# A change to a kernel

A Trainium2 kernel in raw Bass. Each change is traced through the code before it is run; then its result is given, and at the end why.

## The inputs

From the reference program:

~~~python
D_MODEL = 1024
BATCH = 1
SEQ = 512
DEPTH = 1
N_MEM = 256
A_HEADS = 8
A_HEAD_DIM = 64
A_WIDTH = A_HEADS * A_HEAD_DIM
IDX_HEADS = 8
IDX_DIM = 64
TOPK_MAX = 256
Q_BLOCK = 128
CONV_WIDTH = 512
CONV_K = 3
X_HEADS = 4
X_HEAD_DIM = D_MODEL // X_HEADS
D_FF = 2816
ROPE_THETA = 10000.0
EPS = 1e-6
SPLITS = (A_WIDTH, A_HEAD_DIM, A_HEAD_DIM, IDX_HEADS * IDX_DIM, IDX_DIM, IDX_HEADS,
          CONV_WIDTH, CONV_WIDTH, CONV_WIDTH, D_MODEL, D_MODEL)
IN_WIDTH = (A_WIDTH + 2 * A_HEAD_DIM + IDX_HEADS * IDX_DIM + IDX_DIM + IDX_HEADS
            + 3 * CONV_WIDTH + 2 * D_MODEL)
GRID_W = 64
H_A = 8
QK_NOPE = 64
QK_ROPE = 32
V_DIM_A = 64
Q_LORA = 256
KV_LORA = 128
H_B = 8
KV_B = 2
HD_B = 64
D_FF_2 = 4 * D_MODEL
PLE_DIM = 256
IN_SPLITS = [Q_LORA, KV_LORA + QK_ROPE, H_B * HD_B, KV_B * HD_B, KV_B * HD_B, D_MODEL, D_MODEL]
D_IN = sum(IN_SPLITS)
_drawn_inputs = setup_inputs
def setup_inputs(seed=0):
    out = dict(first_inputs(seed))
    for name, value in second_inputs(seed + 1).items():
        if name != "x":
            out[name + "_2"] = value
    return out
def setup_inputs(seed=0):
    import zlib
    import numpy as np
    out = dict(_drawn_inputs(seed))
    spreads = {}
    factors = {'ffn2_pre_g': 3.014,
     'ffn2_post_g': 4.015,
     'g_mix_2': 7.441,
     'g_qa_2': 8.0,
     'g_kva_2': 8.0,
     'g_qn_2': 8.0,
     'g_kn_2': 8.0,
     'g_ple_2': 200.0,
     'g_mlp_2': 6.025,
     'p_2': 3.69,
     'w_ple_gate_2': 5.183,
     'w_ple_2': 3.689}
    for name, (base, spread) in spreads.items():
        noise = np.random.default_rng([zlib.crc32(name.encode()), seed]).standard_normal(out[name].shape)
        drawn = base * np.exp(spread * noise) if base else spread * noise
        out[name] = __import__('jax').numpy.asarray(drawn.astype(out[name].dtype))
    for name, factor in factors.items():
        out[name] = (out[name] * factor).astype(out[name].dtype)
    return out
~~~

## The kernel

This version passes the check below. Parts that the changes do not touch are left out, as marked.

~~~python
from contextlib import ExitStack
import numpy as np
import concourse.bass as bass
from concourse import mybir
F32 = mybir.dt.float32
F32R = mybir.dt.float32r
I32 = mybir.dt.int32
ALU = mybir.AluOpType
ACT = mybir.ActivationFunctionType
AX = mybir.AxisListType
P = 128
T = 512
TB = T // P
D = 1024
KC = D // P
N_MEM = 256
# ... lines 17 to 21 left out
HEADS = 8
HD = 64
# ... lines 24 to 26 left out
XH, XD = 4, 256
# ... lines 28 to 39 left out
Z_QL, Z_KVL, Z_KPE, Z_QB, Z_KB, Z_VB, Z_GA, Z_GB = 0, 256, 384, 416, 928, 1056, 1184, 2208
# ... lines 41 to 44 left out
CONV_ROW = G_KVA_ROW + 1
G_QN_ROW = CONV_ROW + 3 * 4
G_KN_ROW = G_QN_ROW + 1
GAIN_ROWS = G_KN_ROW + 1
STEPS = [("ffn1_up_a", 2 * FF_A), ("ffn1_down_a", 2 * KC), ("ffn1_up_b", 2 * FF_B), ("ffn1_down_b", KC),
         ("conv", 12), ("merge_conv", 12), ("index", 5), ("values", 1), ("queries", 5), ("gate_a", 8),
# ... lines 51 to 57 stand in the diff
UNITS = 0
for _name, _n in STEPS:
    FIRST[_name] = UNITS
# ... lines 61 to 67 stand in the diff
    def rotation(half):
        m = np.zeros((P, P), np.float32)
# ... lines 70 to 102 left out
        self.scale = sem("norm_scale")
class Norm:
    def __init__(self, before, chunks, copies, expands=1, heads=False):
        self.before, self.chunks, self.copies, self.expands, self.heads = before, chunks, copies, expands, heads
# ... lines 107 to 123 left out
        self.hi = sem(name + "_hi")
        self.lo = sem(name + "_lo")
class Entry:
    def __init__(self, split, n):
        self.hi, self.lo, self.first = split.hi, split.lo, n * KC
class FfnSems:
    def __init__(self, sem):
        self.gate = sem("ffn_gate")
# ... lines 132 to 135 left out
        self.part = sem("ffn_part")
# ... lines 137 to 162 left out
        self.pv = sem("att_pv")
# ... lines 164 to 166 left out
        self.block0, self.half0, self.piece0 = block0, block0 // 2, piece0
def build(nc, dram, out):
# ... lines 169 to 176 left out
    ident, ones, rot32, rot16, after_query, head_sel = (mats[:, n, :] for n in range(6))
    gains = fixed("gains", [P, GAIN_ROWS], F32)
    tab = fixed("rope_tab", [P, 2, T], F32)
    scale = fixed("scale", [P, T], F32)
# ... lines 181 to 191 left out
    xh = fixed("xh", [P, KC, T], F32R)
    mem_squares = nc.alloc_sbuf_tensor_at("mem_squares", [P, D], F32, offset=place[0] + 4 * T * 4)
    xl = fixed("xl", [P, KC, T], F32R)
# ... lines 195 to 199 left out
    def at(name, kib, shape, dt):
        offset = arena + int(kib * K)
        assert offset + int(np.prod(shape[1:])) * 4 <= nc.sbuf_usable_end, name
        return nc.alloc_sbuf_tensor_at(name, shape, dt, offset=offset)
    f = at("f", 0, [P, KC, T], F32)
    squares = at("squares", 80, [P, 2, T], F32)
    wa = at("work_a", 84, [P, 2, T], F32)
    wb = at("work_b", 88, [P, 2, T], F32)
# ... lines 208 to 235 left out
    mg_h = at("mg_h", 16, [P, KC, T], F32R)
    mg_l = at("mg_l", 32, [P, KC, T], F32R)
# ... lines 238 to 247 left out
    go_h = at("go_h", 0, [P, 4, T], F32R)
    go_l = at("go_l", 8, [P, 4, T], F32R)
# ... lines 250 to 255 left out
    g_pt_h = at("g_pt_h", 52, [P, 2, 4, 256], F32R)
    g_pt_l = at("g_pt_l", 60, [P, 2, 4, 256], F32R)
# ... lines 258 to 268 left out
    lv_l = at("lv_l", 47, [P, TB, 192], F32R)
    l_pt_h = at("l_pt_h", 50, [P, 2, 4, 256], F32R)
    l_pt_l = at("l_pt_l", 58, [P, 2, 4, 256], F32R)
    l_x = at("l_x", 66, [P, 4, T], F32)
# ... lines 273 to 278 stand in the diff
    ple = at("ple", 16, [P, KC, T], F32)
    normed = at("normed", 0, [P, KC, T], F32)
    out_rows = at("out_rows", 32, [P, TB, D], F32)
    def mask_of(b):
        lo = b * (b + 1) // 2 * P
        return mask[:, lo:lo + (b + 1) * P]
    def gain(name, k):
        row = GAINS.index(name) * KC + k
# ... lines 287 to 289 left out
    with ExitStack() as ctx:
        def sem(name):
            return ctx.enter_context(nc.semaphore(name))
        bank = [ctx.enter_context(nc.psum_tensor(f"bank{n}", [P, T], F32)) for n in range(8)]
        SPREAD, SUMS = 6, 7
# ... lines 295 to 297 left out
        unit_used = sem("unit_used")
# ... lines 299 to 341 left out
        att = AttentionSems(sem)
        HB = HEADS * TB
        a_main, a_mem = Attention(0, 0), Attention(HB, HEADS)
        a_grp = Attention(HB + XH * TB, HEADS + 4 * XH)
        a_lat = Attention(2 * HB + XH * TB, 2 * HEADS + 4 * XH)
# ... lines 347 to 352 left out
        gx, gx_normed = Rope(sem, "gx"), sem("gx_normed")
        gv_scaled, gv = sem("gv_scaled"), Split(sem, "gv")
# ... lines 355 to 361 stand in the diff
        ml_x, ml_sq, ml_hid = sem("ml_x"), sem("ml_sq"), Split(sem, "ml_hid")
        ml_part, h_mlp = sem("ml_part"), sem("h_mlp")
# ... lines 364 to 368 left out
        def done(u, i=None):
            return u + 2 if i is None else 4 * i + (u + 2)
        @block.sync
        def _(sp):
# ... lines 373 to 379 left out
            def rows(name, c0, width=P, k0=0, nk=KC):
                w = dram[name][0][k0 * P:(k0 + nk) * P]
                return w.rearrange("(k p) c -> p k c", p=P)[:, :, c0:c0 + width]
# ... lines 383 to 385 left out
            def fetch(u, src, width):
                load(u, src, width).then_inc(raw_in[u % RING], 16)
# ... lines 388 to 441 left out
            for n in range(8):
                fetch(FIRST["mem_v"] + n, rows("xattn_w_kv", D + n // 4 * T, T, k0=2 * (n % 4), nk=2), T)
            for m in range(KC):
                fetch(FIRST["x_q"] + m, rows("xattn_w_q", m * P), P)
            for m in range(KC):
                fetch(FIRST["x_out"] + m, rows("xattn_w_o", m * P), P)
            feed_forward("ffn2")
            u = FIRST["grouped"]
            for c in range(4):
                fetch(u + c, rows("w_in_2", Z_QB + c * P), P)
# ... lines 452 to 474 stand in the diff
                j0 = FF2_HALF * "ab".index(half)
# ... lines 476 to 479 left out
            for n in range(2):
                fetch(FIRST["ple"] + n, rows("w_ple_2", n * T, T, nk=2), T)
            for m in range(KC):
                fetch(FIRST["ple_gate"] + m, rows("w_ple_gate_2", m * P), P)
# ... lines 484 to 495 left out
        def _(pe):
            def three(to, a_hi, a_lo, b_hi, b_lo, start, stop):
                pe.matmul(to, a_hi, b_hi, start=start, stop=False, skip_group_check=True)
                pe.matmul(to, a_hi, b_lo, start=False, stop=False, skip_group_check=True)
                return pe.matmul(to, a_lo, b_hi, start=False, stop=stop, skip_group_check=True)
            def unit(u, i=None):
                pe.wait_ge(lo_ready, u + 1 if i is None else 4 * i + (u + 1))
                return wh[:, u % RING, :], wl[:, u % RING, :]
            def columns(u, to, hi, lo, ks, i=None, start=True, stop=True, width=P, at_col=0, use=True, before=None):
                w_h, w_l = unit(u, i)
                for n, k in enumerate(ks):
                    if before is not None:
                        before(k)
                    c = n * width + at_col
                    last = three(to, w_h[:, c:c + P], w_l[:, c:c + P], hi[:, k, :], lo[:, k, :],
                                 start and n == 0, stop and n == len(ks) - 1)
                if use:
                    last.then_inc(unit_used, 1)
            def sum_squares(N, column=0):
                pe.wait_ge(norm.added, N.add0 + N.chunks)
                for b in range(TB):
                    last = pe.matmul(bank[SUMS][:, column + b:column + b + 1], square_sum[:, b * P:(b + 1) * P], ones[:, 0:1],
# ... lines 518 to 579 left out
            def attention(A, blocks, logits, blocks_of_keys, values, exp_reads_psum=True, lead=None):
                lo, hi = blocks
                for n in range(lo, hi + 6):
                    r = A.block0 + n
                    if n < hi:
                        if n >= lo + 3:
                            pe.wait_ge(att.exp if exp_reads_psum else att.top, r - 2)
                        if lead is not None:
                            lead(n)
                        logits(n, bank[n % 3]).then_inc(att.logits, 1)
                    m, r = n - 3, A.block0 + n - 3
                    if lo <= m < hi:
                        pe.wait_ge(att.probs, r + 1)
                        if m >= lo + 2:
                            pe.wait_ge(att.pt.lo, r - 1)
                        for s in range(blocks_of_keys(m)):
                            last = pe.transpose(bank[3 + m % 2][:, s * P:(s + 1) * P],
                                                probs[:, r % 3, s * P:(s + 1) * P], ident)
                        last.then_inc(att.turned, 1)
                    if (n - 6) % 2 == 0 and lo <= n - 6 < hi:
                        g = (n - 6) // 2
                        pe.wait_ge(att.pt.lo, A.block0 + 2 * g + 2)
                        values(g).then_inc(att.pv, 1)
# ... lines 603 to 737 left out
            for n in range(8):
# ... lines 739 to 744 left out
                w_h, w_l = unit(FIRST["mem_v"] + n)
                for kk in range(2):
                    k = 2 * q + kk
                    for b in range(MB):
                        last = three(bank[(4, 0)[c] + b][:], memt_h[:, k, b * P:(b + 1) * P], memt_l[:, k, b * P:(b + 1) * P],
# ... lines 750 to 764 left out
            def mem_logits(n, to):
                head, b = n // TB, n % TB
                q = slice(b * P, (b + 1) * P)
                for k in (2 * head, 2 * head + 1):
                    last = three(to[:, 0:N_MEM], xq_h[:, k, q], xq_l[:, k, q], mk_h[:, k, :], mk_l[:, k, :],
                                 k % 2 == 0, k % 2 == 1)
                return last
            def mem_values(g):
                head, slot = g // 2, (a_mem.half0 + g) % 2
                if g >= 1:
                    pe.wait_ge(att.out.lo, a_mem.piece0 + 2 * g)
                for c in range(2):
                    f0 = head * XD + c * P
                    for s in range(MB):
                        last = three(bank[5 + c][:, 0:256], mv_h[:, s, f0:f0 + P], mv_l[:, s, f0:f0 + P],
                                     x_pt_h[:, slot, s, :], x_pt_l[:, slot, s, :], s == 0, s == MB - 1)
                return last
            pe.wait_ge(xq.lo, KC)
            attention(a_mem, (0, XH * TB), mem_logits, lambda n: MB, mem_values)
            pe.wait_ge(att.out.lo, a_mem.piece0 + 4 * XH)
            out_projection(FIRST["x_out"], xo_full, xh, xl, None)
# ... lines 786 to 788 left out
            def turn_grouped(n):
                if n >= 2:
# ... lines 791 to 796 stand in the diff
                for b in range(TB):
                    to = bank[SUMS][:, 12 * b + 2 * r:12 * b + 2 * r + 2]
                    last = pe.matmul(to, squares[:, c % 2, b * P:(b + 1) * P], head_sel[:, 0:2],
                                     start=r == 0 and b == 0, stop=False, skip_group_check=True)
                last.then_inc(norm.summed, 1)
            entry(x_mix2, n_mix2, FIRST["grouped"])
            for r in (4, 5):
                pe.wait_ge(gx.x, r - 3)
                columns(FIRST["grouped"] + r, bank[r % 4][:], xh, xl, range(KC))
                head_squares(2 * r - 8)
                head_squares(2 * r - 7)
            w_h, w_l = unit(FIRST["grouped"] + 6)
            pe.wait_ge(norm.scale, n_mix2.scale0 + 1)
            for b in range(TB):
                for k in range(KC):
                    last = three(bank[6][:, b * P:(b + 1) * P], xh[:, k, b * P:(b + 1) * P], xl[:, k, b * P:(b + 1) * P],
                                 w_h[:, k * P:(k + 1) * P], w_l[:, k * P:(k + 1) * P], k == 0, k == KC - 1)
            last.then_inc(unit_used, 1)
            head_squares(4)
            head_squares(5)
            for n in range(6):
                if n >= 2:
                    pe.wait_ge(gx_normed, n - 1)
                pe.wait_ge(norm.expand, n_heads.expand0 + n + 1)
# ... lines 821 to 829 stand in the diff
                q, kv = slice(b * P, (b + 1) * P), head // 4
                return three(to[:], gq_h[half, head // 2, q], gq_l[half, head // 2, q],
                             gk_h[half, kv, :], gk_l[half, kv, :], True, True)
            pe.wait_ge(gx.out.lo, 6)
            pe.wait_ge(gv.lo, 4)
# ... lines 835 to 841 stand in the diff
                columns(u + r, bank[r][:], xh, xl, range(KC))
            sum_squares(n_cq)
            spread(n_cq)
            sum_squares(n_ckv, 8)
# ... lines 846 to 852 stand in the diff
                    for k in range(2):
                        w = slice(k * 2 * QW + q * QW, k * 2 * QW + (q + 1) * QW)
                        three(bank[q][0:QW, :], w_h[:, w], w_l[:, w], cq_h[:, k, :], cq_l[:, k, :], k == 0, k == 1)
                kv0 = 4 * QW
                for q in range(2):
                    w = slice(kv0 + q * P, kv0 + (q + 1) * P)
# ... lines 859 to 871 stand in the diff
                return three(to[:], lq_h[0:QW, head % 2, q], lq_l[0:QW, head % 2, q],
                             lk_h[0:QW, head % 2, :], lk_l[0:QW, head % 2, :], True, True)
            pe.wait_ge(l_lat.lo, 3)
            for c in range(4):
# ... lines 876 to 881 left out
                attention(a_lat, (2 * TB * c, 2 * TB * (c + 1)), lat_logits, lambda n: TB,
                          lambda g: paired_values(a_lat, g, lambda n: TB,
                                                  lambda head, s: (lv_h[:, s, :], lv_l[:, s, :]), l_pt_h, l_pt_l,
# ... lines 885 to 919 stand in the diff
                        sum_squares(n_mlp)
                    if opening and q == 1:
                        spread(n_mlp)
            def mlp_down(first, kept, k0, i, opening=False):
                for q in range(RING):
# ... lines 925 to 927 left out
                    columns(first + q, bank[4 + m][:], hid_h, hid_l, range(q % 2 * KC, q % 2 * KC + KC), i,
                            start=q % 2 == 0, stop=q % 2 == 1,
                            before=(lambda k: pe.wait_ge(ml_hid.lo, k0 + k + 1)) if opening and m == 0 else None)
# ... lines 931 to 936 stand in the diff
            with pe.Fori(0, FF2_HALF // RING) as i:
# ... lines 938 to 942 left out
            for n in range(2):
                w_h, w_l = unit(FIRST["ple"] + n)
                for m in range(4):
# ... lines 946 to 951 left out
                    to = bank[m if n == 0 else (4, 5, 0, 1)[m]]
                    for k in range(2):
                        w = slice(k * T + m * P, k * T + (m + 1) * P)
                        last = three(to[:], w_h[:, w], w_l[:, w], pt_h[:, k, :], pt_l[:, k, :], k == 0, k == 1)
# ... lines 956 to 971 left out
            for k in range(KC):
# ... lines 973 to 975 left out
                for b in range(TB):
                    last = pe.transpose(bank[end_bank[k % 4]][:, b * P:(b + 1) * P], normed[:, k, b * P:(b + 1) * P], ident)
                last.then_inc(end_turned, 1)
        @block.scalar
        def _(act):
# ... lines 981 to 990 left out
            def ahead(u, i=None):
                hi(u + LOOKAHEAD, i)
# ... lines 993 to 1007 left out
            def feed_forward(name, S, X, N, NP, updated, first):
                u = FIRST[name + "_up_a"]
                def pair(u, j, i, n, opening=False):
# ... lines 1011 to 1019 left out
                    act.wait_ge(ffn.prod, S.hid0 + j + 1 if i is None else 2 * i + (S.hid0 + j + 1))
                    dst = hid_h[:, n, :] if i is None else hid_h[:, 2 * i + n, :]
                    act.activation(dst, wb[:, c, :], ACT.Copy).then_inc(ffn.hid.hi, 1)
# ... lines 1023 to 1028 left out
                with act.Fori(0, KC // 2) as i:
                    for q in range(RING):
                        ahead(u + q, i)
# ... lines 1032 to 1035 left out
                u = FIRST[name + "_down_b"]
                for m in range(KC):
# ... lines 1038 to 1047 stand in the diff
                            act.wait_ge(att.turned, r - 2)
                        src = source(n)
                        act.activation(probs[:, r % 3, 0:src.shape[1]], src, ACT.Exp, bias=top[:, r % 4:r % 4 + 1],
                                       scale=exp_scale, accum_out=sums[:, r % 4:r % 4 + 1]).then_inc(att.exp, 1)
                    m, r = n - 1, A.block0 + n - 1
                    if lo <= m < hi_:
                        act.wait_ge(att.inv, r + 1)
                        p = probs[:, r % 3, 0:blocks_of_keys(m) * P]
                        act.activation(p, p, ACT.Copy, scale=invs[:, r % 4:r % 4 + 1]).then_inc(att.probs, 1)
                    m, r = n - 3, A.block0 + n - 3
                    if lo <= m < hi_:
                        g = A.half0 + m // 2
                        act.wait_ge(att.turned, r + 1)
                        if g >= 2:
                            act.wait_ge(att.pv, g - 1)
                        w = blocks_of_keys(m)
                        act.activation(p_h[:, g % 2, 0:w, m % 2 * P:(m % 2 + 1) * P],
                                       bank[3 + m % 2][:, 0:w * P].rearrange("p (s q) -> p s q", q=P),
                                       ACT.Copy).then_inc(att.pt.hi, 1)
                    if (n - 7) % 2 == 0 and lo <= n - 7 < hi_:
                        output(A, (n - 7) // 2, outputs)
# ... lines 1069 to 1072 left out
            def paired(o_h):
                def outputs(g):
                    head, half = g // 2, g % 2
                    if head % 2 == 0:
                        return []
                    return [(o_h[:, head // 2, half * 256:(half + 1) * 256], bank[5 + half][:, 0:256])]
                return outputs
# ... lines 1080 to 1157 left out
            for k in range(KC):
                act.wait_ge(mem_turned, k // 2 + 1)
                act.activation(memt_h[:, k, :], bank[k // 2][:, k % 2 * N_MEM:(k % 2 + 1) * N_MEM], ACT.Copy,
                               scale=gain("mem_g", k)).then_inc(memt.hi, 1)
# ... lines 1162 to 1199 left out
            for r in range(6):
# ... lines 1201 to 1205 left out
                else:
                    act.wait_ge(gx.x, r - 1)
                    square(n_heads, r - 2, g_x[:, r - 2, :])
            ahead(FIRST["grouped"] + 6)
            for r in (4, 5):
                act.wait_ge(gx.x, r + 1)
                square(n_heads, r, g_x[:, r, :])
            act.wait_ge(gv_scaled, TB)
# ... lines 1214 to 1227 stand in the diff
                    act.wait_ge(lx, r)
                    N, k = ((n_cq, 0), (n_cq, 1), (n_ckv, 0))[r - 1]
                    square(N, k, l_x[:, r - 1, :])
            for k in range(3):
                act.wait_ge(l_normed, k + 1)
                act.activation((cq_h[:, 0, :], cq_h[:, 1, :], ck_h[:])[k], (wb[:, 0, :], wb[:, 1, :], wa[:, 0, :])[k],
                               ACT.Copy).then_inc(l_lat.hi, 1)
            act.wait_ge(kpe.sum, 1)
            for q in range(2):
# ... lines 1237 to 1243 stand in the diff
                    act.activation(l_q[0:QW, q, :], bank[q][0:QW, :], ACT.Copy).then_inc(lq.x, 1)
                for q in range(2):
# ... lines 1246 to 1272 stand in the diff
                act.wait_ge(h_out, m + 1)
                scaled(x_mlp, "g_mlp_2", m)
# ... lines 1275 to 1281 stand in the diff
                               ACT.Copy).then_inc(ml_hid.hi, 1)
            def mlp_up(u, j0, i):
                for q in range(RING):
                    ahead(u + q, i)
                    mlp_chunk(j0 + q, i, q)
            u = FIRST["mlp_up_a"]
            ahead(u)
            ahead(u + 1)
# ... lines 1290 to 1302 left out
            def leave_mlp(i):
                for q in range(RING):
                    ahead(FIRST["mlp_down_b"] + q, i)
                    if q % 2 == 1:
# ... lines 1307 to 1311 left out
                        if i is None:
                            g, x, to = gains[:, row:row + 1], h[:, m, :], xh[:, m, :]
                        else:
                            g, x, to = gains[:, bass.ds(2 * i + row, 1)], h[:, 2 * i + m, :], xh[:, 2 * i + m, :]
# ... lines 1316 to 1340 left out
        def _(dve):
# ... lines 1342 to 1393 left out
            def feed_forward(name, S, N, NP):
# ... lines 1395 to 1400 left out
                    def at(v):
                        return 2 * i + (S.hid0 + v)
# ... lines 1403 to 1416 left out
                with dve.Fori(0, KC // 2) as i:
                    for m in range(2):
                        dve.wait_ge(unit_used, done(u + 2 * m + 1, i))
                        dve.tensor_copy(f[:, 2 * i + m, :], bank[4 + m][:]).then_inc(ffn.part, 1)
# ... lines 1421 to 1425 left out
                dve.wait_ge(ffn.part, S.out0 + KC)
                for m in range(KC):
                    dve.wait_ge(unit_used, done(u + m))
                    dve.tensor_tensor(f[:, m, :], bank[4 + m % 2][:], f[:, m, :], ALU.add).then_inc(ffn.full, 1)
# ... lines 1430 to 1438 stand in the diff
                        find_top(n, r).then_inc(att.top, 1)
                    m, r = n - 1, A.block0 + n - 1
                    if lo <= m < hi_:
                        c = slice(r % 4, r % 4 + 1)
                        dve.wait_ge(att.exp, r + 1)
                        dve.reciprocal(invs[:, c], sums[:, c]).then_inc(att.inv, 1)
                    m, r = n - 4, A.block0 + n - 4
                    if lo <= m < hi_:
                        w, g = blocks_of_keys(m), A.half0 + m // 2
                        part = (slice(None), g % 2, slice(0, w), slice(m % 2 * P, (m % 2 + 1) * P))
                        dve.wait_ge(att.pt.hi, r + 1)
                        dve.tensor_tensor(p_l[part], bank[3 + m % 2][:, 0:w * P].rearrange("p (s q) -> p s q", q=P),
                                          p_h[part].bitcast(F32), ALU.subtract).then_inc(att.pt.lo, 1)
                    if (n - 7) % 2 == 0 and lo <= n - 7 < hi_:
                        for piece, to, src, top_ in outputs((n - 7) // 2):
                            dve.wait_ge(att.out.hi, A.piece0 + piece + 1)
                            dve.tensor_tensor(to, src, top_.bitcast(F32), ALU.subtract).then_inc(att.out.lo, 1)
            def plain_top(width):
                return lambda n, r: dve.tensor_reduce(top[:, r % 4:r % 4 + 1], bank[n % 3][:, 0:width], AX.X, ALU.max, negate=True)
            def paired(o_h, o_l):
                def outputs(g):
                    head, half = g // 2, g % 2
                    if head % 2 == 0:
                        return []
                    part = (slice(None), head // 2, slice(half * 256, (half + 1) * 256))
                    return [(head // 2 * 2 + half, o_l[part], bank[5 + half][:, 0:256], o_h[part])]
                return outputs
# ... lines 1466 to 1481 left out
            for j in range(4):
                c, b0, s0 = j % 2, 3 * (j % 2), 7 * j
# ... lines 1484 to 1676 left out
            def mem_pieces(g):
                out = []
                for c in range(2):
                    part = (slice(None), g // 2 * 2 + c, slice(g % 2 * 256, (g % 2 + 1) * 256))
# ... lines 1681 to 1699 left out
            for n in range(4):
                kv, par = n // 2, n % 2
                part = (slice(None), kv, slice(None), slice(par * P, par * P + HD))
                dve.wait_ge(gv.hi, n + 1)
                dve.tensor_tensor(gv_l[part], g_v[:, :, kv * HD:(kv + 1) * HD], gv_h[part].bitcast(F32), ALU.subtract).then_inc(gv.lo, 1)
            newton(n_heads, HD, slice(0, 12 * TB))
            dve.wait_ge(tab_in, 32)
            def grouped_sum(n):
                r = GROUPED_ORDER[n]
                dve.wait_ge(gx.rot, n + 1)
                dve.tensor_tensor(g_x[:, r, :], bank[n % 2][:], tab[:, 1, :], ALU.mult).then_inc(gx.sin, 1)
                dve.wait_ge(gx.sin, n + 1)
                dve.tensor_tensor(wb[:, n % 2, :], wb[:, n % 2, :], g_x[:, r, :], ALU.add).then_inc(gx.sum, 1)
            def grouped_lo(n):
                r = GROUPED_ORDER[n]
# ... lines 1715 to 1720 stand in the diff
                dve.tensor_copy(expand[:].rearrange("p b (h c) -> p b h c", c=HD),
                                by_head[:, :, 2 * r:2 * r + 2].unsqueeze(3).to_broadcast([P, TB, 2, HD])).then_inc(norm.expand, 1)
# ... lines 1723 to 1726 left out
                                         bank[4 + n % 2][:], ALU.mult, ALU.mult).then_inc(gx_normed, 1)
# ... lines 1728 to 1738 stand in the diff
                dve.tensor_tensor(l_x[:, r, :], bank[r][:], scale[:], ALU.mult).then_inc(lx, 1)
            dve.wait_ge(unit_used, done(u + 3))
            dve.tensor_tensor(l_x[:, 3, :], bank[3][:], scale[:], ALU.mult).then_inc(kpe.x, 1)
# ... lines 1742 to 1769 left out
            for q in range(2):
                dve.wait_ge(kpe.out.hi, q + 1)
                dve.tensor_tensor(lk_l[NOPE:QW, q, :], wa[NOPE:QW, 1, :], lk_h[NOPE:QW, q, :].bitcast(F32),
                                  ALU.subtract).then_inc(kpe.out.lo, 1)
            zero(lv_h[:, :, HD:P])
            zero(lv_l[:, :, HD:P]).then_inc(v_zero, 1)
            for c in range(4):
                for q in range(2):
                    dve.wait_ge(lq.x, 2 * c + q + 1)
                    dve.tensor_tensor(wb[0:QW, q, :], l_q[0:QW, q, :], tab[0:QW, 0, :], ALU.mult).then_inc(lq.cos, 1)
                for q in range(2):
                    dve.wait_ge(lk.hi, 2 * c + q + 1)
                    dve.tensor_tensor(lk_l[0:NOPE, q, :], bank[2 + q][0:NOPE, :], lk_h[0:NOPE, q, :].bitcast(F32),
                                      ALU.subtract).then_inc(lk.lo, 1)
                for q in range(2):
# ... lines 1785 to 1787 left out
                    dve.wait_ge(lq.sin, 2 * c + q + 1)
                    dve.tensor_tensor(wb[0:QW, q, :], wb[0:QW, q, :], l_q[0:QW, q, :], ALU.add).then_inc(lq.sum, 1)
# ... lines 1790 to 1819 stand in the diff
            remainder(x_mlp, KC - 1, "g_mlp_2")
# ... lines 1821 to 1827 stand in the diff
            def mlp_up(first, j0, i):
                for q in range(RING):
                    c = q % 2
                    dve.wait_ge(unit_used, done(first + q, i))
                    dve.tensor_tensor(wa[:, c, :], bank[q][:], scale[:], ALU.mult).then_inc(ml_x, 1)
                    dve.wait_ge(ml_x, 4 * i + (j0 + q + 1))
                    dve.scalar_tensor_tensor(wb[:, c, :], wa[:, c, :], 0.0, wa[:, c, :], ALU.max, ALU.mult).then_inc(ml_sq, 1)
                    dve.wait_ge(ml_hid.hi, 4 * i + (j0 + q + 1))
                    dve.tensor_tensor(hid_l[:, 4 * i + q, :], wb[:, c, :], hid_h[:, 4 * i + q, :].bitcast(F32),
                                      ALU.subtract).then_inc(ml_hid.lo, 1)
            def mlp_down(first, kept, i, split, opening=False):
                for m in range(2):
                    dve.wait_ge(unit_used, done(first + 2 * m + 1, i))
                    x = h[:, 2 * i + m, :]
                    dve.tensor_tensor(x, bank[4 + m][:], x, ALU.add).then_inc(kept, 1)
# ... lines 1843 to 1891 left out
    columns = np.concatenate([np.ravel(v) for v in vectors]).reshape(GAIN_ROWS, P).T
# ... lines 1893 to 1902 left out
~~~

## The check

Each version is built for the chip and then run in the instruction-level simulator with its race detector on. The run must end, and the outputs must be finite and agree with the reference within bounds. A version can fail by a data race, a semaphore race, a deadlock, NaN or inf, wrong values, a read of memory that it has not written, or a refusal by the build. The simulator fills memory that was never written with NaN and refuses most reads of bytes that still belong to an earlier tile.

## Change 1, to the kernel above

~~~diff
--- before.py
+++ after.py
@@ -51,7 +51,7 @@
          ("attn_out", 4), ("mix_out", 8),
          ("mem_k", 8), ("mem_v", 8), ("x_q", 8), ("x_out", 8),
          ("ffn2_up_a", 2 * FF_A), ("ffn2_down_a", 2 * KC), ("ffn2_up_b", 2 * FF_B), ("ffn2_down_b", KC),
-         ("grouped", 7), ("latent", 4), ("latent_heads", 4), ("merge", 24), ("out", 8),
+         ("grouped", 7), ("gates_a", 6), ("gates_b", 6), ("latent", 4), ("latent_heads", 8), ("merge", 8), ("out", 8),
          ("mlp_up_a", FF2_HALF), ("mlp_down_a", FF2_HALF), ("mlp_up_b", FF2_HALF), ("mlp_down_b", FF2_HALF),
          ("ple", 2), ("ple_gate", 8)]
 FIRST = {}
@@ -61,7 +61,10 @@
     UNITS += _n
 assert UNITS % RING == 0
 TWO_PART = [FIRST["index"] + 4, FIRST["values"], FIRST["queries"] + 4, FIRST["grouped"] + 4, FIRST["grouped"] + 5,
-            *[FIRST["latent_heads"] + c for c in range(4)]]
+            *[FIRST["latent_heads"] + 2 * c for c in range(4)]]
+GATE_STEPS = (2, 7, 12, 17, 22, 27)
+def gate_unit(g):
+    return FIRST["gates_a"] + g if g < 12 else FIRST["latent_heads"] + 2 * (g - 12) + 1
 def shape_constants():
     i = np.arange(P)
     ident = np.eye(P, dtype=np.float32)
@@ -273,6 +276,9 @@
     l_q = at("l_q", 84, [P, 2, T], F32)
     lo_h = at("lo_h", 66, [P, 4, T], F32R)
     lo_l = at("lo_l", 74, [P, 4, T], F32R)
+    gate_stage = at("gate_stage", 82, [P, T], F32)
+    gates_back = at("gates_back", 48, [P, 4, 2, T], F32)
+    gate_store = nc.dram_tensor("gate_store", (2 * KC, P, T), F32, kind="Internal").ap()
     p_rows = at("p_rows", 0, [P, TB, PLE], F32)
     pt_h = at("pt_h", 4, [P, 2, T], F32R)
     pt_l = at("pt_l", 8, [P, 2, T], F32R)
@@ -355,7 +361,10 @@
         lx, l_normed, l_lat = sem("lx"), sem("l_normed"), Split(sem, "l_lat")
         kpe = Rope(sem, "kpe")
         lq, lk, lv = Rope(sem, "lq"), Split(sem, "lk"), Split(sem, "lv")
-        me_gate, me_sig, me_term, me_sum = sem("me_gate"), sem("me_sig"), sem("me_term"), sem("me_sum")
+        gate_scaled, gate_sig = sem("gate_scaled"), sem("gate_sig")
+        gate_out = sem("gate_out")
+        gate_in = [sem(f"gate_in{n}") for n in range(4)]
+        me_term, me_sum = sem("me_term"), sem("me_sum")
         merged2 = Split(sem, "merged2")
         h_out = sem("h_out")
         p_turned, p_split = sem("p_turned"), Split(sem, "p_split")
@@ -452,23 +461,25 @@
             for kv in range(2):
                 fetch_twin(u + 4 + kv, "w_in_2", Z_KB + kv * HD)
             fetch(u + 6, rows("w_in_2", Z_VB), P)
+            def fetch_gate(g):
+                fetch(gate_unit(g), rows("w_in_2", (Z_GA, Z_GB)[g % 2] + g // 2 * P), P)
+            for g in range(12):
+                fetch_gate(g)
             u = FIRST["latent"]
             for c in range(2):
                 fetch(u + c, rows("w_in_2", Z_QL + c * P), P)
             fetch(u + 2, rows("w_in_2", Z_KVL), P)
             fetch(u + 3, rows("w_in_2", Z_KPE - NOPE), P)
             for c in range(4):
-                u = FIRST["latent_heads"] + c
+                u = FIRST["latent_heads"] + 2 * c
                 load(u, rows("w_qb_2", 2 * c * QW, 2 * QW, nk=2), 2 * QW).then_inc(raw_in[u % RING], 16)
                 sp.dma_start(raw[:, u % RING, 4 * QW:4 * QW + 2 * P],
                              dram["w_kvb_2"][0][:, 2 * c * P:2 * (c + 1) * P]).then_inc(raw_in[u % RING], 16)
+                fetch_gate(12 + c)
             for p in range(4):
-                u = FIRST["merge"] + 6 * p
+                u = FIRST["merge"] + 2 * p
                 fetch(u, rows("w_oa_2", 2 * P * p, 2 * P, nk=4), 2 * P)
                 fetch(u + 1, rows("w_ob_2", 2 * P * p, 2 * P, nk=4), 2 * P)
-                for q in range(2):
-                    fetch(u + 2 + 2 * q, rows("w_in_2", Z_GA + (2 * p + q) * P), P)
-                    fetch(u + 3 + 2 * q, rows("w_in_2", Z_GB + (2 * p + q) * P), P)
             for m in range(KC):
                 fetch(FIRST["out"] + m, rows("w_o_2", m * P), P)
             for half in "ab":
@@ -791,6 +802,10 @@
                     pe.wait_ge(gx.sin, n - 1)
                 pe.wait_ge(gx_normed, n + 1)
                 pe.matmul(bank[n % 2][:], rot16, g_x[:, GROUPED_ORDER[n], :], start=True, stop=True).then_inc(gx.rot, 1)
+            def gate(g, to, banks=1):
+                if g >= banks:
+                    pe.wait_ge(gate_scaled, g - banks + 1)
+                columns(gate_unit(g), bank[to][:], xh, xl, range(KC))
             def head_squares(r):
                 c = n_heads.chunk0 + r
                 pe.wait_ge(norm.squares, c + 1)
@@ -821,9 +836,13 @@
                 for b in range(TB):
                     last = pe.matmul(bank[4 + n % 2][:, b * P:(b + 1) * P], expand[:, b, :], ident, start=True, stop=True)
                 last.then_inc(norm.spread, 1)
+                if n == 0:
+                    pe.wait_ge(gx.x, 4)
+                gate(n, 2 + n % 2, 2)
                 if n >= 1:
                     turn_grouped(n - 1)
             turn_grouped(5)
+            pe.wait_ge(gate_scaled, 6)
             def grp_logits(n, to):
                 head, b = n // TB, n % TB
                 half = slice(head % 2 * HD, head % 2 * HD + HD)
@@ -835,7 +854,8 @@
             attention(a_grp, (0, HB), grp_logits, lambda n: TB,
                       lambda g: paired_values(a_grp, g, lambda n: TB,
                                               lambda head, s: (gv_h[:, head // 4, s, :], gv_l[:, head // 4, s, :]),
-                                              g_pt_h, g_pt_l))
+                                              g_pt_h, g_pt_l),
+                      lead=lambda n: gate(6 + GATE_STEPS.index(n), 7) if n in GATE_STEPS else None)
             u = FIRST["latent"]
             pe.wait_ge(att.out.lo, a_grp.piece0 + HEADS)
             for r in range(4):
@@ -846,7 +866,7 @@
             rotate(kpe, 0, l_x[:, 3, :], rot16, 4)
             spread(n_ckv, 5)
             def lat_heads(c):
-                w_h, w_l = unit(FIRST["latent_heads"] + c)
+                w_h, w_l = unit(FIRST["latent_heads"] + 2 * c)
                 if c >= 1:
                     pe.wait_ge(att.out.lo, a_lat.piece0 + 2 * c)
                 for q in range(2):
@@ -859,13 +879,14 @@
                     three(bank[2 + q][:], w_h[:, w], w_l[:, w], ck_h[:], ck_l[:], True, True)
                 v_h, v_l = (w[:, kv0:kv0 + 2 * P].rearrange("p (h c) -> p h c", c=P)[:, :, NOPE:P] for w in (w_h, w_l))
                 for b in range(TB):
-                    last = three(bank[7][:, b * P:(b + 1) * P].rearrange("p (h c) -> p h c", c=HD),
+                    last = three(bank[6][:, b * P:(b + 1) * P].rearrange("p (h c) -> p h c", c=HD),
                                  ck_h[:, b * P:(b + 1) * P], ck_l[:, b * P:(b + 1) * P], v_h, v_l, True, True)
                 last.then_inc(unit_used, 1)
                 if c == 0:
                     pe.wait_ge(kpe.sin, 1)
                 for q in range(2):
                     rotate(lq, 2 * c + q, l_q[0:QW, q, :], rot16, 4 + q, slice(0, QW))
+                gate(12 + c, 7)
             def lat_logits(n, to):
                 head, b = n // TB, n % TB
                 q = slice(b * P, (b + 1) * P)
@@ -885,35 +906,31 @@
                                                   first_pair=c))
             pe.wait_ge(att.out.lo, a_lat.piece0 + HEADS)
             for p in range(4):
-                u = FIRST["merge"] + 6 * p
-                if p >= 1:
-                    pe.wait_ge(me_sum, 2 * p)
+                u, b0 = FIRST["merge"] + 2 * p, 4 * (p % 2)
+                if p >= 2:
+                    pe.wait_ge(me_term, 4 * (p - 1))
                 for branch, (o_h, o_l) in enumerate(((lo_h, lo_l), (go_h, go_l))):
                     for q in range(2):
-                        columns(u + branch, bank[2 * branch + q][:], o_h, o_l, range(4), width=2 * P, at_col=q * P,
+                        columns(u + branch, bank[b0 + 2 * branch + q][:], o_h, o_l, range(4), width=2 * P, at_col=q * P,
                                 use=q == 1)
-                for n in range(4):
-                    columns(u + 2 + n, bank[4 + n][:], xh, xl, range(KC))
             u = FIRST["out"]
             for m in range(KC):
                 if m >= 3:
                     pe.wait_ge(h_out, m - 2)
                 elif m == 0:
-                    pe.wait_ge(me_gate, 2 * KC)
-                columns(u + m, bank[4 + m % 3][:], mg_h, mg_l, range(KC),
+                    pe.wait_ge(me_term, 3 * KC // 2)
+                columns(u + m, bank[1 + m % 3][:], mg_h, mg_l, range(KC),
                         before=(lambda k: pe.wait_ge(merged2.lo, k + 1)) if m == 0 else None)
             pe.wait_ge(p_in, 16)
             pe.wait_ge(me_sum, KC)
             for k in range(2):
                 for b in range(TB):
-                    last = pe.transpose(bank[2 + k][:, b * P:(b + 1) * P], p_rows[:, b, k * P:(k + 1) * P], ident)
+                    last = pe.transpose(bank[4 + k][:, b * P:(b + 1) * P], p_rows[:, b, k * P:(k + 1) * P], ident)
                 last.then_inc(p_turned, 1)
             def mlp_up(first, j0, i, opening=False):
                 for q in range(RING):
                     if not opening:
                         pe.wait_ge(ml_x, 4 * i + (j0 + q - 3))
-                    elif q == 2:
-                        pe.wait_ge(p_split.lo, 2)
                     columns(first + q, bank[q][:], xh, xl, range(KC), i,
                             before=entering(x_mlp) if opening and q == 0 else None)
                     if opening and q == 0:
@@ -931,6 +948,7 @@
             mlp_up(FIRST["mlp_up_a"], 0, None, opening=True)
             with pe.Fori(1, FF2_HALF // RING) as i:
                 mlp_up(FIRST["mlp_up_a"], 0, i)
+            pe.wait_ge(p_split.lo, 2)
             mlp_down(FIRST["mlp_down_a"], ml_part, 0, None, opening=True)
             with pe.Fori(1, KC // 2) as i:
                 mlp_down(FIRST["mlp_down_a"], ml_part, 0, i)
@@ -1038,10 +1056,12 @@
                     ahead(u + m)
                     act.wait_ge(ffn.full, S.out0 + m + 1)
                     square(NP, m, f[:, m, :])
-            def attention(A, blocks, source, exp_scale, blocks_of_keys, p_h, outputs):
+            def attention(A, blocks, source, exp_scale, blocks_of_keys, p_h, outputs, lead=None):
                 lo, hi_ = blocks
                 for n in range(lo, hi_ + 6):
                     r = A.block0 + n
+                    if lead is not None:
+                        lead(n)
                     if n < hi_:
                         act.wait_ge(att.top, r + 1)
                         if r >= 3:
@@ -1214,14 +1234,27 @@
             for kv in range(2):
                 for par in range(2):
                     act.activation(gv_h[:, kv, :, par * P:par * P + HD], g_v[:, :, kv * HD:(kv + 1) * HD], ACT.Copy).then_inc(gv.hi, 1)
+            def gate(g):
+                act.wait_ge(gate_scaled, g + 1)
+                act.activation(gate_stage[:], gate_stage[:], ACT.Sigmoid).then_inc(gate_sig, 1)
+                act.wait_ge(gate_sig, g + 1)
+                act.dma_start(gate_store[g], gate_stage[:]).then_inc(gate_out, 16)
             for n, r in enumerate(GROUPED_ORDER):
+                ahead(gate_unit(n))
+                gate(n)
                 act.wait_ge(gx.sum, n + 1)
                 act.activation(gq_h[:, r, :] if r < 4 else gk_h[:, r - 4, :], wb[:, n % 2, :], ACT.Copy,
                                scale=HD ** -0.5 if r < 4 else 1.0).then_inc(gx.out.hi, 1)
             act.wait_ge(gx.sin, 6)
             act.dma_start(tab[:], tabs[:, 1]).then_inc(tab_in, 16)
             act.wait_ge(gv.lo, 4)
-            attention(a_grp, (0, HB), lambda n: bank[n % 3][:], 1.0, lambda n: TB, g_pt_h, paired(go_h))
+            def grouped_gates(n):
+                if n in GATE_STEPS:
+                    ahead(gate_unit(6 + GATE_STEPS.index(n)))
+                if n - 2 in GATE_STEPS:
+                    gate(6 + GATE_STEPS.index(n - 2))
+            attention(a_grp, (0, HB), lambda n: bank[n % 3][:], 1.0, lambda n: TB, g_pt_h, paired(go_h), grouped_gates)
+            act.wait_ge(gate_out, 16 * 12)
             for r in range(4):
                 ahead(FIRST["latent"] + r)
                 if r >= 1:
@@ -1237,7 +1270,7 @@
                 act.activation(lk_h[NOPE:QW, q, :], wa[NOPE:QW, 1, :], ACT.Copy).then_inc(kpe.out.hi, 1)
             act.wait_ge(kpe.out.lo, 2)
             for c in range(4):
-                u = FIRST["latent_heads"] + c
+                u = FIRST["latent_heads"] + 2 * c
                 ahead(u)
                 act.wait_ge(unit_used, done(u))
                 for q in range(2):
@@ -1246,27 +1279,30 @@
                     act.activation(lk_h[0:NOPE, q, :], bank[2 + q][0:NOPE, :], ACT.Copy).then_inc(lk.hi, 1)
                 for q in range(2):
                     act.activation(lv_h[:, :, q * P:q * P + HD],
-                                   bank[7][:].rearrange("p (s c) -> p s c", c=P)[:, :, q * HD:(q + 1) * HD],
+                                   bank[6][:].rearrange("p (s c) -> p s c", c=P)[:, :, q * HD:(q + 1) * HD],
                                    ACT.Copy).then_inc(lv.hi, 1)
                 for q in range(2):
                     act.wait_ge(lq.sum, 2 * c + q + 1)
                     act.activation(lq_h[0:QW, q, :], wb[0:QW, q, :], ACT.Copy, scale=QW ** -0.5).then_inc(lq.out.hi, 1)
+                ahead(u + 1)
                 attention(a_lat, (2 * TB * c, 2 * TB * (c + 1)), lambda n: bank[n % 3][:], 1.0, lambda n: TB, l_pt_h,
-                          paired(lo_h))
-            def merge_chunk(m):
-                c = m % 2
-                for n, t in enumerate((wa, wb)):
-                    act.wait_ge(me_gate, 2 * m + n + 1)
-                    act.activation(t[:, c, :], t[:, c, :], ACT.Sigmoid).then_inc(me_sig, 1)
-                act.wait_ge(me_sum, m + 1)
-                act.activation(mg_h[:, m, :], wa[:, c, :], ACT.Copy).then_inc(merged2.hi, 1)
-            for p in range(4):
-                u = FIRST["merge"] + 6 * p
-                for n in range(6):
-                    ahead(u + n)
-                    if n >= 4:
-                        merge_chunk(2 * p + n - 4)
-            act.wait_ge(unit_used, done(FIRST["merge"] + 23))
+                          paired(lo_h), lambda n: gate(12 + c) if n == 2 * TB * c + 2 else None)
+            def gates_from_dram(m):
+                act.dma_start(gates_back[:, m % 4], gate_store[2 * m:2 * m + 2].rearrange("g p t -> p g t")
+                              ).then_inc(gate_in[m % 4], 16)
+            act.wait_ge(gate_out, 16 * 2 * KC)
+            act.wait_ge(att.pv, a_lat.half0 + HB // 2)
+            for m in range(4):
+                gates_from_dram(m)
+            for m in range(KC):
+                ahead(FIRST["merge"] + m)
+                if m % 2 == 1:
+                    for n in (m - 1, m):
+                        act.wait_ge(me_sum, n + 1)
+                        act.activation(mg_h[:, n, :], wa[:, n % 2, :], ACT.Copy).then_inc(merged2.hi, 1)
+                        if n < 4:
+                            gates_from_dram(n + 4)
+            act.wait_ge(unit_used, done(FIRST["merge"] + 7))
             act.dma_start(p_rows[:], dram["p_2"][0, 0].rearrange("(b p) c -> p b c", p=P)).then_inc(p_in, 16)
             for m in range(KC):
                 ahead(FIRST["out"] + m)
@@ -1275,7 +1311,7 @@
                 square(n_mlp, m, h[:, m, :])
             for k in range(2):
                 act.wait_ge(p_turned, k + 1)
-                act.activation(pt_h[:, k, :], bank[2 + k][:], ACT.Copy).then_inc(p_split.hi, 1)
+                act.activation(pt_h[:, k, :], bank[4 + k][:], ACT.Copy).then_inc(p_split.hi, 1)
             def mlp_chunk(j, i, n):
                 act.wait_ge(ml_sq, j + 1 if i is None else 4 * i + (j + 1))
                 act.activation(hid_h[:, n, :] if i is None else hid_h[:, 4 * i + n, :], wb[:, n % 2, :],
@@ -1430,9 +1466,11 @@
                     if m >= 1:
                         add_squares(NP, m - 1)
                 add_squares(NP, KC - 1)
-            def attention(A, blocks, find_top, blocks_of_keys, p_h, p_l, outputs):
+            def attention(A, blocks, find_top, blocks_of_keys, p_h, p_l, outputs, lead=None):
                 lo, hi_ = blocks
                 for n in range(lo, hi_ + 6):
+                    if lead is not None:
+                        lead(n)
                     if n < hi_:
                         r = A.block0 + n
                         dve.wait_ge(att.logits, r + 1)
@@ -1715,6 +1753,11 @@
                 a, b, s = (gq_l[:, r, :], gq_h[:, r, :], HD ** -0.5) if r < 4 else (gk_l[:, r - 4, :], gk_h[:, r - 4, :], 1.0)
                 dve.wait_ge(gx.out.hi, n + 1)
                 dve.scalar_tensor_tensor(a, wb[:, n % 2, :], s, b.bitcast(F32), ALU.mult, ALU.subtract).then_inc(gx.out.lo, 1)
+            def gate(g, source):
+                dve.wait_ge(unit_used, done(gate_unit(g)))
+                if g:
+                    dve.wait_ge(gate_out, 16 * g)
+                dve.tensor_tensor(gate_stage[:], bank[source][:], scale[:], ALU.mult).then_inc(gate_scaled, 1)
             by_head = n_y[:, 0:12 * TB].rearrange("p (b c) -> p b c", c=12)
             for n, r in enumerate(GROUPED_ORDER):
                 dve.wait_ge(norm.spread, n_heads.expand0 + n)
@@ -1728,11 +1771,14 @@
                 dve.wait_ge(gx_normed, n + 1)
                 dve.tensor_tensor(wb[:, n % 2, :], g_x[:, r, :], tab[:, 0, :], ALU.mult).then_inc(gx.cos, 1)
                 if n >= 1:
+                    gate(n - 1, 2 + (n - 1) % 2)
                     grouped_sum(n - 1)
             grouped_lo(4)
+            gate(5, 3)
             grouped_sum(5)
             grouped_lo(5)
-            attention(a_grp, (0, HB), plain_top(T), lambda n: TB, g_pt_h, g_pt_l, paired(go_h, go_l))
+            attention(a_grp, (0, HB), plain_top(T), lambda n: TB, g_pt_h, g_pt_l, paired(go_h, go_l),
+                      lambda n: gate(6 + GATE_STEPS.index(n - 1), 7) if n - 1 in GATE_STEPS else None)
             u = FIRST["latent"]
             for r in range(3):
                 dve.wait_ge(unit_used, done(u + r))
@@ -1790,30 +1836,33 @@
                 for q in range(2):
                     part = (slice(None), slice(None), slice(q * P, q * P + HD))
                     dve.wait_ge(lv.hi, 2 * c + 2)
-                    dve.tensor_tensor(lv_l[part], bank[7][:].rearrange("p (s c) -> p s c", c=P)[:, :, q * HD:(q + 1) * HD],
+                    dve.tensor_tensor(lv_l[part], bank[6][:].rearrange("p (s c) -> p s c", c=P)[:, :, q * HD:(q + 1) * HD],
                                       lv_h[part].bitcast(F32), ALU.subtract).then_inc(lv.lo, 1)
                 for q in range(2):
                     dve.wait_ge(lq.out.hi, 2 * c + q + 1)
                     dve.scalar_tensor_tensor(lq_l[0:QW, q, :], wb[0:QW, q, :], QW ** -0.5, lq_h[0:QW, q, :].bitcast(F32),
                                              ALU.mult, ALU.subtract).then_inc(lq.out.lo, 1)
-                attention(a_lat, (2 * TB * c, 2 * TB * (c + 1)), plain_top(T), lambda n: TB, l_pt_h, l_pt_l, paired(lo_h, lo_l))
-            for m in range(KC):
-                p, c, u = m // 2, m % 2, FIRST["merge"] + 6 * (m // 2)
+                attention(a_lat, (2 * TB * c, 2 * TB * (c + 1)), plain_top(T), lambda n: TB, l_pt_h, l_pt_l, paired(lo_h, lo_l),
+                          lambda n: gate(12 + c, 7) if n == 2 * TB * c + 1 else None)
+            def merged_lo(m):
+                dve.wait_ge(merged2.hi, m + 1)
+                dve.tensor_tensor(mg_l[:, m, :], wa[:, m % 2, :], mg_h[:, m, :].bitcast(F32), ALU.subtract).then_inc(merged2.lo, 1)
+            for m in range(KC):
+                c, b0 = m % 2, 4 * (m // 2 % 2)
+                dve.wait_ge(unit_used, done(FIRST["merge"] + m // 2 * 2 + 1))
+                dve.wait_ge(gate_in[m % 4], 16 * (m // 4 + 1))
+                if m >= 2:
+                    dve.wait_ge(merged2.lo, m - 1)
                 for n, t in enumerate((wa, wb)):
-                    dve.wait_ge(unit_used, done(u + 2 + 2 * c + n))
-                    if n == 0 and m >= 2:
-                        dve.wait_ge(merged2.hi, m - 1)
-                    dve.tensor_tensor(t[:, c, :], bank[4 + 2 * c + n][:], scale[:], ALU.mult).then_inc(me_gate, 1)
-                for n, t in enumerate((wa, wb)):
-                    dve.wait_ge(me_sig, 2 * m + n + 1)
-                    dve.tensor_tensor(t[:, c, :], bank[2 * n + c][:], t[:, c, :], ALU.mult).then_inc(me_term, 1)
+                    dve.tensor_tensor(t[:, c, :], bank[b0 + 2 * n + c][:], gates_back[:, m % 4, n, :], ALU.mult).then_inc(me_term, 1)
                 dve.wait_ge(me_term, 2 * m + 2)
                 dve.tensor_tensor(wa[:, c, :], wa[:, c, :], wb[:, c, :], ALU.add).then_inc(me_sum, 1)
-                dve.wait_ge(merged2.hi, m + 1)
-                dve.tensor_tensor(mg_l[:, m, :], wa[:, c, :], mg_h[:, m, :].bitcast(F32), ALU.subtract).then_inc(merged2.lo, 1)
+                if m >= 1:
+                    merged_lo(m - 1)
+            merged_lo(KC - 1)
             for m in range(KC):
                 dve.wait_ge(unit_used, done(FIRST["out"] + m))
-                dve.tensor_tensor(h[:, m, :], bank[4 + m % 3][:], h[:, m, :], ALU.add).then_inc(h_out, 1)
+                dve.tensor_tensor(h[:, m, :], bank[1 + m % 3][:], h[:, m, :], ALU.add).then_inc(h_out, 1)
                 if m >= 1:
                     remainder(x_mlp, m - 1, "g_mlp_2")
                     add_squares(n_mlp, m - 1)
@@ -1821,7 +1870,7 @@
             add_squares(n_mlp, KC - 1)
             for k in range(2):
                 dve.wait_ge(p_split.hi, k + 1)
-                dve.tensor_tensor(pt_l[:, k, :], bank[2 + k][:], pt_h[:, k, :].bitcast(F32), ALU.subtract).then_inc(p_split.lo, 1)
+                dve.tensor_tensor(pt_l[:, k, :], bank[4 + k][:], pt_h[:, k, :].bitcast(F32), ALU.subtract).then_inc(p_split.lo, 1)
             newton(n_mlp, D)
             lay_out(n_mlp)
             dve.wait_ge(norm.scale, n_mlp.scale0 + 1)
~~~

### Trace

1. Hunks in order.
- `STEPS`: adds `gates_a` 6 and `gates_b` 6, sets `latent_heads` to 8 and `merge` to 8. `TWO_PART` takes every second latent unit, and `GATE_STEPS` and `gate_unit` are new.
- Buffers: `gate_stage` (82 KiB, 2 KiB), `gates_back` (48 KiB, 16 KiB), DRAM `gate_store` [16, P, T].
- Semaphores: `gate_scaled`, `gate_sig`, `gate_out`, `gate_in[4]`; `me_gate` and `me_sig` go.
- Sync: gate weights are fetched before `latent` and between the latent heads.
- PE: `gate` in the grouped loop (banks 2, 3), in `a_grp` and after `lat_heads` (bank 7). Latent values move to bank 6. Merge alternates banks 0-3 and 4-7, out uses banks 1-3, p transposes use 4, 5, and the `p_split.lo` wait moves.
- ACT: sigmoid, store, reload, `lead`.
- DVE: gate scaling, `lead`, and the merge with delayed `merged_lo`.

2. Unit count. Before: 7+4+4+24 = 39. After: 7+6+6+4+8+8 = 39. `FIRST["out"]` and all later units keep their numbers, so the ring slots of the `Fori` loops hold. `gate_unit(g)` for g = 6..11 runs into `gates_b`, which follows `gates_a` directly. For g = 12..15 it gives latent offsets 1, 3, 5, 7. Fetch order is grouped, 0..11, latent, (head, gate)×4, merge pairs. PE consumes in that order and increments `unit_used` once per unit. ACT calls `ahead` on each of the 39 once, in order. The count that turns `TWO_PART` into `raw_in` values is left out; the list names exactly the units with two DMAs.

3. Grouped loop: can it deadlock? PE n=0 waits `gx.x` 4, so banks 2 and 3 (r=2, 3) have been read; gate 0 goes to bank 2. PE n=1: gate 1 to bank 3, then `turn_grouped(0)`. DVE n=1: `gate(0, 2)` waits only for the unit, scales, then `grouped_sum(0)`. ACT n=0: `gate_scaled` 1, sigmoid, DMA, then `gx.sum` 1. PE n=2 waits `gate_scaled` 1, met at DVE n=1. DVE n=2 waits `gate_out` 16, issued by ACT n=0, which needs nothing past DVE n=1. Last trip: DVE n=5 scales gate 4 and sums 4, letting ACT n=4 finish, so `grouped_lo(4)` passes. Then `gate(5, 3)` waits 80, `grouped_sum(5)` follows, and ACT n=5 ends. No cycle. Weights: `ahead(gate_unit(n))` prepares a later unit while needing only earlier ones used.

4. Is `gate_stage` free? It covers 82-84 KiB, which is `squares[:, 1]` (80-84). The first write is DVE gate 0, after `newton(n_heads, ...)`, which needs the sums of all six `head_squares`. `lo_l` ends at exactly 82. ACT writes squares again in the latent part after `act.wait_ge(gate_out, 16 * 12)`. Gate 12 writes after the latent norms are consumed: PE runs `lat_heads(0)` after `l_lat.lo` 3, and the DVE waits for gate 12's unit. The out-phase squares follow ACT's wait for 256. Other grouped buffers' offsets are left out; squares itself had to be live at that point.

5. Does `gate_out` count mixed DMAs? DVE waits `16 * g` before scaling g, and ACT issues DMA g after `gate_scaled` g+1. One store is in flight at a time, which meets the Trainium skill's warning in "DMA: Bandwidth & Descriptors" that two DMAs in flight sharing a semaphore can satisfy a wait early. ACT also waits `gate_sig` g+1 before issuing the DMA, so the sigmoid has landed.

6. Grouped attention. Before it PE waits `gate_scaled` 6, freeing banks 2 and 3. Gate 6: PE n=2, DVE n=3, ACT n=4. Gate 7: PE n=7 waits `gate_scaled` 7 (DVE n=3), DVE n=8 waits 112 (ACT n=4's store). ACT reaches n=4 with tops up to n=3 only. Gate 11: PE n=27, DVE n=28, ACT n=29, all inside 0..37. Bank 7 is outside logits 0-2, transposes 3-4 and values 5-6. The later `sum_squares` in bank 7 comes after `att.out.lo`, past DVE n=28.

7. Latent heads. Values now go to bank 6, which is both `SPREAD` and an attention output bank. c=0: PE waited `l_lat.lo` 3, after the normalised reads of the spread bank. c≥1: PE waits `att.out.lo` at `2 * c`, so earlier outputs were read. Within the same c, may `paired_values` overwrite bank 6 before `lv_l` is made? The exact wait is in lines left out (876-881), but values read `lv_l`, whose last write is the DVE instruction reading bank 6 and incrementing `lv.lo`; the operand needs that wait, which follows `lv.hi`. That closes the bank too. The rotations use 4 and 5. Gate 12+c in bank 7 waits `gate_scaled` 12+c; DVE scales at n=8c+1 and ACT stores at n=8c+2. No cycle for c=0, 1 or 3.

8. Reload. `gates_back` covers 48-64: over `lv_l` (47-50), `l_pt_h` (50-58) and part of `l_pt_l` (58-66). ACT waits `att.pv` at `half0 + 16`, the last values matmul, hence all reads and prior writes. It also waits `gate_out` 256, so all 16 DRAM blocks have landed. `mg_l` ends at 48 and `lo_h` starts at 66. `gate_store[2m:2m+2]` rearranged is [P, 2, T], equal to the destination, with partitions in dim 0. Load n+4 follows `me_sum` n+1, after the DVE reads of that slot. DVE waits 16, then 32, on each of four semaphores.

9. Merge. Even g is GA and multiplies bank b0+c (latent); odd is GB with b0+2+c (grouped), the old pairing. PE p=2 waits `me_term` 4 (m=0, 1), p=3 waits 8. p=1 enters 4-7 after gate 15 and the outputs were read. DVE m=1 does its sum, then `merged_lo(0)` waits hi 1; ACT writes that after `me_sum` 1. DVE m=2 waits `merged2.lo` 1 before touching slot 0 of `wa`/`wb`; the add of m=0 finished, as hi depended on `me_sum`. m=7 waits lo 6; `merged_lo(7)` waits hi 8, supplied by ACT m=7. ACT m=3 waits `me_sum` 4, which needs only units 0-3. No cycle.

10. Out and after. `me_term` 12 means m=0..5 were read, so banks 0-3 are free while 6 and 7 still read 4-7. Out uses 1, 2, 3, then bank 1 after `h_out` 1. Transposes into 4 and 5 wait `me_sum` 8. `mlp_up` opening uses 0-3; its `x_mlp` entries follow all `h_out` reads. `mlp_down` uses 4 and 5 after `p_split.lo` 2. `p_rows` over `go_h` waits unit merge+7, the last merge unit.

11. Do `scale` and `xh` still hold the mix values at the early gates? The grouped and latent projections use the same pair before and after, and the old merge used both later still. Gate inputs are unchanged. The `lead` arguments land in the right positions on all three engines.

12. No fault was found. The riskiest new access is the DMA into `gates_back` over the latent probabilities, closed by `act.wait_ge(att.pv, a_lat.half0 + HB // 2)`; next is bank 6 for the latent values. What remains uncertain is the unprinted `raw_in` count and the grouped buffer offsets. The forecast is a pass.

Verdict before the run: it passes the check (chance of passing: 86 in 100).

### Result

The version passed the check.

## Why change 1 passed

A near version failed with a data race:

~~~text
PsumBankConflict: PSUM bank conflict (core 0): PE WRITE(bank0) and the earlier DVE READ(bank0) both use PSUM bank 0, partitions 0-31, and nothing orders them: the earlier instruction is DVE instruction #1465 and engine PE is only synchronized with DVE instructions through #1459.
Prior Instruction I-15220 : DVE TensorTensor wait:S[unit_used]>=270 out=[dt.float32@h_62_set+3072:[[4096, 128], [1, 512]]] in=[dt.float32@bank0_set:[[512, 128], [1, 512]], dt.float32@h_62_set+3072:[[4096, 128], [1, 512]]] op=AluOpType.add  update:S[h_out]++1
[cut]
~~~

From that version to this one:

~~~diff
--- before.py
+++ after.py
@@ -920,5 +920,5 @@
                 elif m == 0:
                     pe.wait_ge(me_term, 3 * KC // 2)
-                columns(u + m, bank[m % 3][:], mg_h, mg_l, range(KC),
+                columns(u + m, bank[1 + m % 3][:], mg_h, mg_l, range(KC),
                         before=(lambda k: pe.wait_ge(merged2.lo, k + 1)) if m == 0 else None)
             pe.wait_ge(p_in, 16)
@@ -1863,5 +1863,5 @@
             for m in range(KC):
                 dve.wait_ge(unit_used, done(FIRST["out"] + m))
-                dve.tensor_tensor(h[:, m, :], bank[m % 3][:], h[:, m, :], ALU.add).then_inc(h_out, 1)
+                dve.tensor_tensor(h[:, m, :], bank[1 + m % 3][:], h[:, m, :], ALU.add).then_inc(h_out, 1)
                 if m >= 1:
                     remainder(x_mlp, m - 1, "g_mlp_2")
~~~

The easiest place to break is the hand-over from the out projection to the first up-projection of the MLP. In the opening `mlp_up`, `columns(first + q, bank[q][:], ...)` writes bank 0 at q = 0 with no `ml_x` wait. Apart from the weight wait in `unit`, its only new guard is `before=entering(x_mlp)`, taken chunk by chunk.

On DVE, `remainder(x_mlp, m - 1, ...)` follows the add of chunk m, so the entry for k = 0 can be ready after the add of m = 1. The last `h_out` wait on PE, at m = 7, asks for 5, which covers adds 0 to 4.

The near version put m = 6 in bank 6 % 3 = 0. Its message names that add: `h` at offset 3072 = 6 × 512, reading bank 0, DVE #1465, with PE synchronized only through #1459 (likely the add of m = 4).

`bank[1 + m % 3]` on both engines keeps the out projection in banks 1 to 3. Bank 0's last earlier reader is then merge chunk 4, covered by `pe.wait_ge(me_term, 3 * KC // 2)`, which is 12. Bank 1 is written at q = 1, after q = 0 has entered all eight chunks; the last `remainder` follows the last add. The body of `entering` is left out, so its exact wait is likely. The deciding rule is the message's: PE and DVE uses of one bank and partitions must be ordered.

On a chip. No chip run of this version is shown, and a pass in the simulator leaves that open.

The trace in hindsight. The forecast was right, but its reason for the riskiest place was wrong. Step 10 decided that place and contains the false statement: "its `x_mlp` entries follow all `h_out` reads". The first entry needs only the remainder of chunk 0, which follows adds 0 and 1; only the last two entries follow all eight, since `remainder` for chunk 6 comes after the add of m = 7. By that reasoning the near version would also have been clean. Bank 0 is safe because the out projection no longer uses it. Step 12 ranked `gates_back` and bank 6 as riskiest and missed this bank. Steps 4, 7 and 2 rested partly on left-out lines: the grouped offsets, the wait before the latent values and the `raw_in` count. The pass settles those doubts for the simulator only.

To carry over. When PSUM banks are renumbered at a boundary between phases, compare the next phase's first write to each bank with the last read of that bank, and count only the waits met before that first write; a wait taken per chunk guards the first matmul only as far as its first chunk.
